# A change to a kernel

A Trainium2 kernel in raw Bass. Each change is traced through the code before it is run; then its result is given, and at the end why.

## The inputs

From the reference program:

~~~python
D_MODEL = 1024
BATCH = 1
SEQ = 512
DEPTH = 2
DEC_BATCH = 8
DEC_SEQ = 4
PAST_LEN = 1024
PAGE_SIZE = 128
N_AB_LAYERS = (DEPTH + 1) // 2
N_C_LAYERS = DEPTH // 2
N_HEADS_A = 8
HEAD_DIM_A = 64
ATTN_W = N_HEADS_A * HEAD_DIM_A
MOBA_BLOCK = 256
MOBA_TOPK = 3
Q_CHUNK = 32
CONV_CH = D_MODEL // 2
CONV_W = 3
IN_AB = 3 * ATTN_W + 3 * CONV_CH
CHUNK_C = 128
N_GROUPS_C = 8
C_WIDTH = D_MODEL
C_GROUP = C_WIDTH // N_GROUPS_C
D_FF = 4 * D_MODEL
EPS = 1e-6
kernel_name = "moba_shortconv_gmlp_hybrid_step"
_drawn_inputs = setup_inputs
def setup_inputs(seed: int = 0) -> dict:
    key = jax.random.key(seed)
    ks = jax.random.split(key, 24)
    n_pages = PAST_LEN // PAGE_SIZE
    n_used = DEC_BATCH * n_pages
    n_pool = n_used + n_used // 4
    page_table = jax.random.permutation(ks[0], n_pool)[:n_used].reshape(DEC_BATCH, n_pages).astype(jnp.int32)
    def nrm(k, shape, scale=1.0):
        return jax.random.normal(k, shape, jnp.float32) * scale
    return {
        "x_prompt": nrm(ks[1], (BATCH, SEQ, D_MODEL)),
        "x_sample": nrm(ks[2], (DEC_BATCH, DEC_SEQ, D_MODEL)),
        "cache_k": nrm(ks[3], (N_AB_LAYERS, n_pool, PAGE_SIZE, N_HEADS_A, HEAD_DIM_A)),
        "cache_v": nrm(ks[4], (N_AB_LAYERS, n_pool, PAGE_SIZE, N_HEADS_A, HEAD_DIM_A)),
        "state_conv": nrm(ks[5], (N_AB_LAYERS, DEC_BATCH, CONV_W - 1, CONV_CH)),
        "page_table": page_table,
        "c_prompt": nrm(ks[6], (BATCH, D_MODEL)),
        "c_sample": nrm(ks[7], (DEC_BATCH, D_MODEL)),
        "norm_g": 1.0 + nrm(ks[8], (DEPTH, 2, D_MODEL), 0.02),
        "w_ada": nrm(ks[9], (DEPTH, D_MODEL, 6 * D_MODEL), D_MODEL ** -0.5),
        "b_ada": nrm(ks[10], (DEPTH, 6 * D_MODEL), 0.02),
        "w_in_ab": nrm(ks[11], (N_AB_LAYERS, D_MODEL, IN_AB), D_MODEL ** -0.5),
        "conv_w": nrm(ks[12], (N_AB_LAYERS, CONV_W, CONV_CH), CONV_W ** -0.5),
        "w_out_ab": nrm(ks[13], (N_AB_LAYERS, ATTN_W + CONV_CH, D_MODEL), (ATTN_W + CONV_CH) ** -0.5),
        "w_in_c": nrm(ks[14], (N_C_LAYERS, D_MODEL, 2 * C_WIDTH), D_MODEL ** -0.5),
        "g_v": 1.0 + nrm(ks[15], (N_C_LAYERS, C_WIDTH), 0.02),
        "w_s": nrm(ks[16], (N_C_LAYERS, N_GROUPS_C, CHUNK_C, CHUNK_C), CHUNK_C ** -0.5),
        "b_s": 1.0 + nrm(ks[17], (N_C_LAYERS, N_GROUPS_C, CHUNK_C), 0.02),
        "w_out_c": nrm(ks[18], (N_C_LAYERS, C_WIDTH, D_MODEL), C_WIDTH ** -0.5),
        "w_ff1": nrm(ks[19], (DEPTH, D_MODEL, D_FF), D_MODEL ** -0.5),
        "w_ff2": nrm(ks[20], (DEPTH, D_FF, D_MODEL), D_FF ** -0.5),
        "g_final": 1.0 + nrm(ks[21], (D_MODEL,), 0.02),
    }
def setup_inputs(seed=0):
    import zlib
    import numpy as np
    out = dict(_drawn_inputs(seed))
    spreads = {}
    factors = {'g_v': 2.883, 'b_s': 7.503, 'g_final': 2.733}
    for name, (base, spread) in spreads.items():
        noise = np.random.default_rng([zlib.crc32(name.encode()), seed]).standard_normal(out[name].shape)
        drawn = base * np.exp(spread * noise) if base else spread * noise
        out[name] = __import__('jax').numpy.asarray(drawn.astype(out[name].dtype))
    for name, factor in factors.items():
        out[name] = (out[name] * factor).astype(out[name].dtype)
    return out
~~~

## The kernel

This version passes the check below. Parts that the changes do not touch are left out, as marked.

~~~python
import concourse.bass as bass
from concourse import mybir
from contextlib import ExitStack
import numpy as np
D = 1024
KC = D // 128
NH, HD = 8, 64
SEQ = 512
NB, NT = 8, 4
PAGE, NPAGES = 128, 8
PAST = PAGE * NPAGES
POOL_PAGES = 80
HALF = 256 + 16
LA = 3
# ... lines 15 to 18 left out
T_AB, T_OUT, T_FF0, T_C, T_OUTC, T_FF1, T_END = 0, 24, 32, 96, 112, 120, 184
def trunk_kernel(nc, a, out):
# ... lines 21 to 25 left out
    top = [16512]
    def place(name, shape, dt=f32, at=None):
        size = 4 * int(np.prod(shape[1:]))
        if at is None:
            at = top[0]
            top[0] += (size + 31) // 32 * 32
        return nc.alloc_sbuf_tensor_at(name, shape, dt, offset=at)
    raw = place("raw_panels", [128, 2, KC, 256])
    w_hi = place("w_hi", [128, WSLOTS, KC, 128], f32r)
    w_lo = place("w_lo", [128, WSLOTS, KC, 128], f32r)
# ... lines 36 to 41 stand in the diff
    pT = place("pT", [128, 8, 128], at=A0)
    k_tok = place("k_tok", [128, 4, 512], at=A0)
# ... lines 44 to 52 left out
    B0 = top[0]
    V0 = B0 + 2 * 17408
    ab = place("ab", [128, 24, 2, HALF])
# ... lines 56 to 64 left out
    ident = place("ident", [128, 128])
    ones = place("ones", [128, 128])
    dist = place("dist", [128, 512])
    head_mask = place("head_mask", [128, 512])
    own_bias = place("own_bias", [128, 16])
    slopes = place("slopes", [128, NH])
    rank4 = place("rank4", [128, 4])
    rep4 = place("rep4", [4, 32])
    blk_mask = place("blk_mask", [32, 32])
    tri = place("tri", [128, 128])
    vec_rows = place("vec_rows", [128, 128], at=B0 + 24576)
# ... lines 76 to 81 stand in the diff
    c_tr = place("c_tr", [128, KC, 9])
    adaT = place("adaT", [128, 96, 9])
    amod = place("amod", [128, KC, 9])
    eps_t = place("eps", [128, 1])
    past_off = place("past_off", [128, 4])
    slope_row = place("slope_row", [128, 1])
    cv_state = place("cv_state", [128, 4, 18])
    st_T = place("st_T", [128, 4, 16])
    rtmp = place("rtmp", [128, 2, 16])
    S0 = top[0]
# ... lines 92 to 109 left out
    k_row = place("k_row", [128, 256], at=S0 + 27968)
    assert S0 + 28992 <= 229344, S0
    dist_h = place("dist_h", [128, 512], at=S0)
    P = place("P", [128, 2, 1280], at=S0 + 2048)
# ... lines 114 to 120 stand in the diff
    gate_s = place("gate_s", [128, 2, 2, HALF], at=S0 + 20480)
    gated = place("gated", [128, 2, HALF], at=S0 + 24832)
    vst = place("vst", [128, 3, 5], at=S0 + 27008)
    y_smp = place("y_smp", [128, KC, 32], at=S0 + 21504)
    y_tok = place("y_tok", [128, 2, D], at=S0 + 13056)
    ctx = ExitStack()
    with ctx:
        G = [ctx.enter_context(nc.psum_tensor(f"gemm{i}", [128, 2, 512], f32)) for i in range(2)]
        XA = ctx.enter_context(nc.psum_tensor("aux_ps", [128, 2, 512], f32))
        ST = ctx.enter_context(nc.psum_tensor("stat_ps", [128, 2, 512], f32))
        AP, TP = XA[:, 0, :], XA[:, 1, :]
        def sem(name):
            return ctx.enter_context(nc.semaphore(name))
        raw_in = [sem("raw_in0"), sem("raw_in1")]
        hi_done, lo_done = sem("hi_done"), sem("lo_done")
# ... lines 136 to 144 stand in the diff
        norm = [{k: sem(f"norm{n}_{k}") for k in ("mod", "sq", "acc", "st", "rs", "u", "s1", "s2", "hf", "hi", "h")}
                for n in range(4)]
        fin = {k: sem(f"fin_{k}") for k in ("sq", "acc", "st", "rs", "y", "tp", "cp")}
        out_done = sem("out_done")
        y_out = [sem("y_out0"), sem("y_out1")]
        tma_pe, tma_ev = sem("tma_pe"), sem("tma_ev")
        tmb_pe, tmb_ev = sem("tmb_pe"), sem("tmb_ev")
        st_in, gm_in, ws_in = sem("st_in"), sem("gm_in"), sem("ws_in")
        pg_in = [sem(f"pg_in{i}") for i in range(8)]
        page_free = sem("page_free")
        qz, q_rdy, kt_act, kt_dve, s_pe = sem("q_zero"), sem("q_rdy"), sem("kt_act"), sem("kt_dve"), sem("s_pe")
        sd, s_exp, p_pe, p_act, o2_pe = sem("s_dve"), sem("s_exp"), sem("p_pe"), sem("p_act"), sem("o2_pe")
        a_s, a_d, a_exp, a_tp, a_ev, a_ev2, a_o, a_out, mix_hi, mix_rdy = (sem(n) for n in (
            "att_scores", "att_dve", "att_exp", "att_tp", "att_ev", "att_ev_dve", "att_o", "att_out", "mix_hi", "mix_rdy"))
        cv, cv_pe, cv_ev = sem("conv_pool"), sem("conv_pe"), sem("conv_ev")
        w_pe, w_dve, v_rows, v_pe, v_act, v_dve, g_pe, g_s, g_hi, g_lo = (sem(n) for n in (
# ... lines 161 to 169 left out
        BANKS = [G[0][:, 0, :], G[0][:, 1, :], G[1][:, 0, :], G[1][:, 1, :]]
# ... lines 171 to 174 left out
        def tok(buf, c, tt):
            return buf[:, c, tt // 2, 128 * (tt % 2):128 * (tt % 2) + 128]
        QOFF = [0, 128, 384, 768]
        VB = [XA[:, :, :], ST[:, :, :]]
        SCB = [BANKS[2][:, 0:128], BANKS[3][:, 0:256], BANKS[2][:, 128:512], AP]
        PTO = [0, 512, 896, 1152]
        PTB = [TP, ST[:, 0, 0:384], BANKS[3][:, 256:512], ST[:, 0, 384:512]]
# ... lines 182 to 198 stand in the diff
        @block.sync
# ... lines 200 to 221 stand in the diff
                sp.dma_start(raw[:, slot, :, :], src).then_inc(raw_in[slot], 16)
            def two_panels(p, view, col, rows=None):
                for s in range(2):
# ... lines 225 to 231 stand in the diff
            sp.wait_ge(const_in, 16 * N_CONST)
            sp.wait_ge(norm[0]["h"], KC)
            def load_pages(m0, cache):
                _, page = nc.values_load_multi_w_load_instructions(pages_ix[0:1, ds(m0, 8)], engines=(mybir.EngineType.SP,),
                                                                   min_val=0, max_val=POOL_PAGES - 1)
                for s in range(8):
                    sp.wait_ge(page_free, m0 + s + 1)
# ... lines 239 to 273 left out
        def _(pool):
            def load_ada(c, slot, src, rows):
                pool.wait_ge(ada_used, c - 1)
                pool.dma_start(ada_w[:, slot, :], src).then_inc(ada_in[slot], 16)
            ada_v = [a["w_ada"][l].rearrange("(k p) (g n) -> g p k n", p=128, n=2048) for l in range(2)]
# ... lines 279 to 283 left out
            def norm_apply(nn):
                s = norm[nn]
                base = 48 * (nn // 2) + (0 if nn % 2 == 0 else 24)
                for c in range(KC):
                    pool.wait_ge(s["u"], c + 1)
                    if c >= 2:
                        pool.wait_ge(s["h"], c - 1)
                        pool.wait_ge(s["hi"], c - 1)
                    nc.gpsimd.tensor_tensor(bt(hf[:, c % 2, :, 256:272]), bt(uu[:, c % 2, :, 256:272]),
                                            per_row(amod[:, c, 1:9]), ALU.mult).then_inc(s["s1"], 1)
# ... lines 294 to 305 stand in the diff
                    load_ada(8 + 2 * j + s, s, ada_v[0][1, :, ds(2 * j + s, 1), :], None)
            for g in range(2):
                pool.wait_ge(tma_ev, g + 1)
                pool.dma_start(out["v_sample"][0, 4 * g:4 * g + 4].rearrange("b t h d -> (b t) (h d)"),
                               v_own[:, g, :]).then_inc(out_done, 16)
            for g in range(2):
# ... lines 312 to 325 stand in the diff
                n[0] += 1
                ins.then_inc(cv, 1)
            def after():
                pool.wait_ge(cv, n[0])
            def smp(ap):
                return ap.rearrange("p (h b) t -> p h b t", h=2)
            for ch in range(4):
# ... lines 333 to 342 left out
                for i in range(3):
                    dst = acc_cv if i == 0 else t_cv
# ... lines 345 to 394 left out
        def _(act):
            A = nc.scalar.activation
            def split_hi(u, slot):
                q, s = u
                act.wait_ge(raw_in[(s // 2) % 2], 16 * q + 16)
                if not (isinstance(q, int) and 4 * q + s < 4):
                    act.wait_ge(unit_done, UD0 + 4 * q + s - 3)
                A(w_hi[:, s, :, :], raw[:, (s // 2) % 2, :, 128 * (s % 2):128 * (s % 2) + 128], ACT.Copy).then_inc(hi_done, 1)
            def ahead(q, s):
                return (q + (s + LA) // 4, (s + LA) % 4)
# ... lines 405 to 408 left out
            def copy_out(t, slot, dst, idx):
                act.wait_ge(unit_done, UD0 + t + 1)
                A(dst[:, ds(idx, 1), :, :], G[slot][:, :, 0:HALF].unsqueeze(1), ACT.Copy).then_inc(psum_free, 1)
# ... lines 412 to 425 left out
            def square(s, m):
                if m == 0:
                    A(ssq[:, :, :], x[:, m, :, :], ACT.Square).then_inc(s["sq"], 1)
# ... lines 429 to 431 left out
                A(sq[:, m % 2, :, :], x[:, m, :, :], ACT.Square).then_inc(s["sq"], 1)
            def norm_rstd(s):
                act.wait_ge(s["st"], 1)
                A(lnt[:, :, :], ST[:, :, 0:HALF], ACT.Ln, bias=eps_t[:, 0:1], scale=1.0 / D).then_inc(s["rs"], 1)
                act.wait_ge(s["rs"], 1)
                A(rstd[:, :, :], lnt[:, :, :], ACT.Exp, scale=-0.5).then_inc(s["rs"], 1)
            def resid_and_squares(T, s, last=False, at=None):
                for m in range(KC):
# ... lines 440 to 442 left out
                    if not (last and t + LA >= T_END):
                        step_none(t // 4, t % 4)
                    if m >= 1:
                        act.wait_ge(psum_free, 2 + t)
# ... lines 447 to 453 stand in the diff
                    act.wait_ge(s["u"], c + 1)
                    if c >= 2:
                        act.wait_ge(s["h"], c - 1)
                    A(hf[:, c % 2, :, 0:256], uu[:, c % 2, :, 0:256], ACT.Identity,
                      bias=adaT[:, sh + c, 0:1], scale=amod[:, c, 0:1]).then_inc(s["hf"], 1)
# ... lines 459 to 464 stand in the diff
            A(c_tr[:, :, :], AP[:, 0:72].rearrange("p (k r) -> p k r", r=9), ACT.Copy).then_inc(act_c, 1)
# ... lines 466 to 488 stand in the diff
                        b, pg = n // 2 % 4, n % 2
                        act.wait_ge(page_free, 64 * g + 8 + n + 1)
                        act.wait_ge(s_pe, 4 * g + quarter) if quarter else None
                        A(kT[:, :, b, 128 * pg:128 * pg + 128], KTB[n % 3].rearrange("p (r n) -> p r n", r=4),
                          ACT.Copy).then_inc(kt_act, 1)
                    if quarter == 1:
                        split_hi(ahead(3 + g, 0), None)
                act.wait_ge(sd, SD0 + SD_STEPS * g + SD_EXP)
                A(s_sb[:, :], s_sb[:, :], ACT.Exp, bias=sm[:, 9:10], scale=SCALE, accum_out=sm[:, 10:11]).then_inc(s_exp, 1)
                copy_out(12 + 4 * g, 0, ab, 16 + 4 * g)
                for n in range(9):
                    act.wait_ge(p_pe, 9 * g + n + 1)
                    if n < 8:
                        A(pT[:, n, :], PTT[n % 3][:, 0:128], ACT.Copy).then_inc(p_act, 1)
                    else:
                        A(pT_own[:, :], PTT[n % 3][0:16, 0:128], ACT.Copy).then_inc(p_act, 1)
# ... lines 505 to 516 stand in the diff
                    sl = P[:, h % 2, QOFF[i]:QOFF[i] + 128 * (i + 1)]
                    A(sl, sl, ACT.Exp, bias=pm[:, h % 2, 4 + i:5 + i], scale=SCALE,
                      accum_out=pm[:, h % 2, 8 + i:9 + i]).then_inc(a_exp, 1)
            exps(0)
# ... lines 521 to 530 stand in the diff
                        act.wait_ge(a_o, h)
                    A(PT[:, PTO[j]:PTO[j] + 512 - 128 * j], PTB[j][:, 0:512 - 128 * j], ACT.Copy).then_inc(a_ev, 1)
                if h % 2:
                    act.wait_ge(a_o, h + 1)
                    A(ab[:, h // 2, :, 0:256], OUTB.rearrange("p (h n) -> p h n", h=2), ACT.Copy).then_inc(a_out, 1)
                for n in range(*MIX_AT.get(h, (0, 0))):
                    c = MIX[n]
                    if c >= 4:
                        act.wait_ge(cv, CV_STEPS * (c - 3))
                    else:
                        act.wait_ge(a_out, c + 1)
                    A(h_hi[:, c, :, :], mix_src(c), ACT.Copy).then_inc(mix_hi, 1)
            act.wait_ge(cv_pe, 2)
            A(cv_out[:, :], TP[0:18, :], ACT.Copy).then_inc(cv_ev, 1)
            act.wait_ge(out_done, 16 * 12)
            resid_and_squares(T_OUT, norm[1], at={7: lambda: ada_copy(2)})
            def ff(layer, T0, s_next):
# ... lines 548 to 613 left out
        def _(dve):
            V = nc.vector
            def split_lo(u):
                q, s = u
                dve.wait_ge(hi_done, 4 * q + s + 1)
                V.tensor_tensor(w_lo[:, s, :, :], raw[:, (s // 2) % 2, :, 128 * (s % 2):128 * (s % 2) + 128],
                                w_hi[:, s, :, :].bitcast(f32), ALU.subtract).then_inc(lo_done, 1)
            def ahead(q, s):
                return (q + (s + LA) // 4, (s + LA) % 4)
            def step_copy(q, s):
                split_lo(ahead(q, s))
            def step_relu(q, s, j, m):
# ... lines 626 to 633 left out
                V.tensor_tensor(hid_lo[:, ds(m, 1), :, :], ffv[:, :, :].unsqueeze(1),
                                hid_hi[:, ds(m, 1), :, :].bitcast(f32), ALU.subtract).then_inc(hid_rdy, 1)
            def step_resid(q, s, r, m, gate, last=False):
# ... lines 637 to 640 left out
                dve.wait_ge(psum_free, t + 2)
# ... lines 642 to 648 left out
                V.tensor_tensor(xs, xs, rtmp[:, :, :], ALU.add).then_inc(psum_free, 1)
            def ada_turn(g):
                dve.wait_ge(ada_tp, g + 1)
                for m in range(4):
                    ins = V.tensor_tensor(
                        adaT[:, ds(16 * g, 16), :].rearrange("p (j m) r -> p j m r", m=4)[:, :, m, :],
                        TP[:, 128 * m:128 * m + 128].rearrange("p (j r) -> p j r", j=4)[:, :, 0:9],
# ... lines 656 to 662 stand in the diff
                V.scalar_tensor_tensor(amod[:, :, :], adaT[:, base + 8:base + 16, :], 1.0,
                                       vec[:, 96 + 8 * nn:104 + 8 * nn].unsqueeze(2).broadcast_to([128, KC, 9]),
                                       ALU.add, ALU.mult).then_inc(s["mod"], 1)
                dve.wait_ge(s["mod"], 1)
                dve.wait_ge(s["rs"], 2)
                def front(c):
                    if c >= 2:
                        dve.wait_ge(s["hf"], c - 1)
                        dve.wait_ge(s["s1"], c - 1)
# ... lines 672 to 677 stand in the diff
                    V.tensor_tensor(h_lo[:, c, :, :], hf[:, c % 2, :, :], h_hi[:, c, :, :].bitcast(f32),
                                    ALU.subtract).then_inc(s["h"], 1)
            V.memset(cT[:, :, :], 0.0).then_inc(dve_init, 1)
# ... lines 681 to 685 left out
            V.reciprocal(c_exp[:, :, :], c_exp[:, :, :]).then_inc(dve_c, 1)
# ... lines 687 to 705 stand in the diff
            dve.wait_ge(qz, 1)
            with dve.Fori(0, 2) as g:
                base = SD0 + SD_STEPS * g
                n = [0]
                def did(ins):
                    n[0] += 1
                    ins.then_inc(sd, 1)
                def after():
                    dve.wait_ge(sd, base + n[0])
# ... lines 715 to 772 left out
                for hh in range(2):
                    rows = slice(64 * hh, 64 * hh + 64)
                    src = TP[rows, 0:128].rearrange("p (b h t) -> p b h t", b=4, h=8)
                    for pr in range(4):
# ... lines 777 to 783 stand in the diff
                ins.then_inc(a_d, 1)
# ... lines 785 to 811 left out
            normalise(0)
# ... lines 813 to 820 stand in the diff
                for j in (1, 3):
                    V.tensor_copy(PT[:, PTO[j]:PTO[j] + 512 - 128 * j], PTB[j][:, 0:512 - 128 * j]).then_inc(a_ev2, 1)
                if h + 1 < NH:
                    normalise(h + 1)
                for n in range(*MIX_AT.get(h, (0, 0))):
                    c = MIX[n]
                    dve.wait_ge(mix_hi, n + 1)
                    V.tensor_tensor(h_lo[:, c, :, :], mix_src(c), h_hi[:, c, :, :].bitcast(f32),
                                    ALU.subtract).then_inc(mix_rdy, 1)
            for m in range(KC):
                step_resid(T_OUT // 4 + m // 4, m % 4, m, m, 16)
            ada_turn(2)
            def ff(layer, T0, R0):
# ... lines 834 to 873 left out
            def v_norm(tt):
                m = 128 if tt < 4 else 32
                dve.wait_ge(v_act, 3 * tt + 3)
                dst = vn[:, tt, :] if tt < 4 else vns[:, :]
# ... lines 878 to 918 left out
        def _(pe):
            mm, tr = nc.tensor.matmul, nc.tensor.transpose
            def products(t, s, slot, k, rhs_hi, rhs_lo, first, last):
                for w, r in ((w_hi, rhs_hi), (w_hi, rhs_lo), (w_lo, rhs_hi)):
                    for half in range(2):
                        ins = mm(G[slot][:, half, 0:HALF], w[:, s, k, :], r[:, k, half, :],
                                 start=(first and w is w_hi and r is rhs_hi), stop=(last and w is w_lo))
                if last:
                    ins.then_inc(unit_done, 1)
            def unit(q, s, rhs_hi, rhs_lo, wait_k=None, slot=None, korder=range(KC)):
                t = 4 * q + s
                pe.wait_ge(lo_done, t + 1)
                pe.wait_ge(psum_free, t + 1 if slot is None else t + 2)
                for n, k in enumerate(korder):
                    if wait_k:
                        wait_k(n)
                    products(t, s, s % 2 if slot is None else slot, k, rhs_hi, rhs_lo, n == 0, n == KC - 1)
            def pair(q, rhs_hi, rhs_lo, wait_k, korder=range(KC)):
                t = 4 * q
                pe.wait_ge(lo_done, t + 2)
                pe.wait_ge(psum_free, t + 2)
                for n, k in enumerate(korder):
                    wait_k(n)
# ... lines 942 to 948 stand in the diff
                    ins = mm(AP[32 * j:32 * j + 32, :], cT[:, k, :], ada_w[:, k % 2, 512 * j:512 * j + 512],
                             start=(k == 0), stop=(k == KC - 1))
                ins.then_inc(ada_used, 1)
            def ada_turn(g):
                pe.wait_ge(ada_copied, g + 1)
                pe.wait_ge(ada_T, g)
                for m in range(4):
                    ins = tr(TP[:, 128 * m:128 * m + 128], ada_sb[:, 128 * m:128 * m + 128], ident[:, :])
                ins.then_inc(ada_tp, 1)
            def norm_stats(s):
                pe.wait_ge(s["acc"], 6)
                pe.wait_ge(s["sq"], 7)
                for half in range(2):
                    mm(ST[:, half, 0:HALF], ones[:, :], ssq[:, half, :], start=True, stop=False)
                pe.wait_ge(s["sq"], 8)
                for half in range(2):
                    ins = mm(ST[:, half, 0:HALF], ones[:, :], sq[:, 1, half, :], start=False, stop=True)
                ins.then_inc(s["st"], 1)
            pe.sem_inc(psum_free, 2)
            pe.sem_inc(page_free, 8)
# ... lines 969 to 981 stand in the diff
                    pe.wait_ge(x_cp, c - 1)
                    pe.wait_ge(x_cs, c - 1)
# ... lines 984 to 994 stand in the diff
                return lambda k: pe.wait_ge(norm[n]["h"], k + 1)
            def with_ada(g, T, rhs_hi, rhs_lo, wait_k, korder=range(KC)):
                ada_chunk(g, 0)
                ada_chunk(g, 1)
                pair(T // 4, rhs_hi, rhs_lo, wait_k, korder)
                for s in range(2, 8):
# ... lines 1001 to 1015 stand in the diff
                def quarter_scores(quarter):
# ... lines 1017 to 1024 left out
                for n in range(32):
                    slot = n % 8
                    pe.wait_ge(pg_in[slot], 128 * g + 16 * (n // 8) + 16)
# ... lines 1028 to 1033 left out
                    if n == 1:
                        pe.wait_ge(q_rdy, g + 1)
                        pe.wait_ge(sd, SD0 + SD_STEPS * g)
# ... lines 1037 to 1044 left out
                for n in range(9):
                    if n >= 3:
                        pe.wait_ge(p_act, 9 * g + n - 2)
                    if n < 8:
                        tr(PTT[n % 3][:, 0:128], s_sb[:, 128 * n:128 * n + 128], ident[:, :]).then_inc(p_pe, 1)
                    else:
                        tr(PTT[n % 3][0:16, 0:128], s_sb[:, PAST:], ident[:, :]).then_inc(p_pe, 1)
# ... lines 1052 to 1054 left out
                def v_page(n):
                    slot, j, b = n % 8, n // 4, n % 4
                    pe.wait_ge(pg_in[slot], 128 * g + 64 + 16 * (n // 8) + 16)
# ... lines 1058 to 1061 left out
                unit(3 + g, 1, h_hi, h_lo, lambda k: v_page(8 + k), slot=0)
                unit(3 + g, 2, h_hi, h_lo, lambda k: v_page(16 + k), slot=0)
                for n in range(24, 32):
                    v_page(n)
# ... lines 1066 to 1084 stand in the diff
                    pe.wait_ge(a_d, AD_STEPS * (h - 1) + 5)
                for i in range(4):
                    q = tok(ab, pr, i)[rows, :]
                    if i < 2:
                        mm(SCB[i], q, ab[rows, 4 + pr, 0, 0:128 * (i + 1)], start=True, stop=True)
                    elif i == 2:
                        mm(SCB[i][:, 0:256], q, ab[rows, 4 + pr, 0, 0:256], start=True, stop=True)
# ... lines 1092 to 1103 stand in the diff
                for j in (1, 3, 0, 2):
                    for i in range(j, 4):
                        ins = tr(PTB[j][:, 128 * (i - j):128 * (i - j) + 128],
                                 P[:, h % 2, QOFF[i] + 128 * j:QOFF[i] + 128 * j + 128], ident[:, :])
# ... lines 1108 to 1110 left out
                if h % 2 == 0 and h:
                    pe.wait_ge(a_out, h // 2)
# ... lines 1113 to 1117 left out
            pe.wait_ge(cv, 4 * CV_STEPS)
            for ch in range(4):
                ins = tr(TP[0:18, 128 * ch:128 * ch + 128], cv_state[:, ch, :], ident[:, :])
            ins.then_inc(cv_pe, 1)
            with_ada(2, T_OUT, h_hi, h_lo, lambda n: pe.wait_ge(mix_rdy, n + 1), MIX)
# ... lines 1123 to 1166 left out
            def v_turn(tt):
# ... lines 1168 to 1171 left out
                for ch in range(KC):
                    m = 128 if tt < 4 else 32
                    src = tok(v_T, ch, tt) if tt < 4 else v_smp[:, ch, :]
# ... lines 1175 to 1215 left out
def kernel(x_prompt, x_sample, cache_k, cache_v, state_conv, page_table, c_prompt, c_sample, norm_g, w_ada, b_ada,
# ... lines 1217 to 1249 left out
    given = dict(x_prompt=x_prompt, x_sample=x_sample, cache_k=cache_k, cache_v=cache_v, state_conv=state_conv,
                 c_prompt=c_prompt, c_sample=c_sample, norm_g=norm_g, w_ada=w_ada, b_ada=b_ada, w_in_ab=w_in_ab,
                 conv_w=conv_w, w_out_ab=w_out_ab, w_in_c=w_in_c, g_v=g_v, w_s=w_s, b_s=b_s, w_out_c=w_out_c,
# ... lines 1253 to 1267 left out
~~~

## The check

Each version is built for the chip and then run in the instruction-level simulator with its race detector on. The run must end, and the outputs must be finite and agree with the reference within bounds. A version can fail by a data race, a semaphore race, a deadlock, NaN or inf, wrong values, a read of memory that it has not written, or a refusal by the build. The simulator fills memory that was never written with NaN and refuses most reads of bytes that still belong to an earlier tile.

## Change 1, to the kernel above

~~~diff
--- before.py
+++ after.py
@@ -36,6 +36,7 @@
     x = place("x_resid", [128, KC, 2, HALF])
     h_hi = place("h_hi", [128, KC, 2, HALF], f32r)
     h_lo = place("h_lo", [128, KC, 2, HALF], f32r)
+    ada_h = place("ada_early_h", [128, 4, 2048], at=top[0] - 2 * 17408)
     A0 = top[0]
     ada_w = place("ada_w", [128, 2, 2048])
     kT = place("kT_pages", [128, 4, 4, 256], at=A0)
@@ -76,6 +77,7 @@
     vec_rows2 = place("vec_rows2", [20, 128], at=B0 + 25088)
     vec = place("vec", [128, 148])
     pages_ix = place("pages_ix", [1, 128], i32)
+    ada_b = place("ada_early_b", [128, 2, 2048], at=B0 + 26624)
     c_rows = place("c_rows", [9, D], at=B0 + 20480)
     cT = place("cT", [128, KC, 32])
     c_exp = place("c_exp", [128, KC, 9])
@@ -114,7 +116,7 @@
     PT = place("PT", [128, 1280], at=S0 + 12288)
     v_tok = place("v_tok", [128, 4, 512], at=S0 + 17408)
     pm = place("pm", [128, 2, 16], at=S0 + 25600)
-    st_rows = place("st_rows", [16, 512], at=S0 + 25728)
+    st_rows = place("st_rows", [16, 512], at=B0 + 14 * 2176)
     cv_out = place("cv_out", [18, 512], at=S0 + 25728)
     vn = place("vn", [128, 4, D], at=S0)
     vns = place("vns", [32, D], at=S0 + 16384)
@@ -136,9 +138,10 @@
         unit_done = sem("unit_done")
         psum_free = sem("psum_free")
         res_tmp, relu_r, relu_hi, hid_rdy = sem("res_tmp"), sem("relu_r"), sem("relu_hi"), sem("hid_rdy")
+        ada0_in = [sem(f"ada0_in{k}") for k in range(KC)]
         ada_in = [sem("ada_in0"), sem("ada_in1")]
         ada_used, ada_copied, ada_tp, ada_T = sem("ada_used"), sem("ada_copied"), sem("ada_tp"), sem("ada_T")
-        c_in, const_in, x_in = sem("c_in"), sem("const_in"), sem("x_in")
+        c_in, vec_in, const_in, x_in = sem("c_in"), sem("vec_in"), sem("const_in"), sem("x_in")
         pe_c, pe_vec, act_c, dve_c, dve_init, dve_vec = (sem("pe_c"), sem("pe_vec"), sem("act_c"), sem("dve_c"),
                                                         sem("dve_init"), sem("dve_vec"))
         pe_x, x_cp, x_cs = sem("pe_x"), sem("x_cp"), sem("x_cs")
@@ -182,17 +185,19 @@
         OUTB = ST[:, 1, :]
         KTB = [BANKS[2], BANKS[3], TP]
         PTT = [TP, BANKS[2], BANKS[3]]
-        TMB = [BANKS[2], BANKS[3], AP, TP, ST[:, 0, :], ST[:, 1, :]]
+        TMA = [AP, TP, ST[:, 0, :], ST[:, 1, :]]
+        TMB = [BANKS[2], BANKS[3], ST[:, 0, :], ST[:, 1, :], TP, ST[:, 0, :], ST[:, 1, :], TP]
+        TMB_USED = {5: 3, 6: 4, 7: 5}
         SD_EXP, SD_P, SD_O2, SD_STEPS = 14, 16, 19, 27
         SD0 = UD0 = HR0 = 1
         AD_NEG, AD_STEPS = 6, 11
         CV_STEPS = 15
         N_STORES = 2 + 2 + 4 + 4 + 2 + 1
-        N_CONST = 17
+        N_CONST = 12
+        ADA0 = [ada_w[:, 0, :], ada_w[:, 1, :]] + [ada_h[:, i, :] for i in range(4)] + [ada_b[:, i, :] for i in range(2)]
         KV_OUT = 4
         MIX = [0, 1, 4, 2, 5, 6, 7, 3]
         MIX_AT = {5: (0, 2), 6: (2, 5), 7: (5, 8)}
-        UNIT_AT = {0: 0, 1: 1, 3: 2, 5: 3}
         def mix_src(c):
             return ab[:, c, :, :] if c < 4 else ab[:, 8 + c, :, :]
         block = ctx.enter_context(nc.Block())
@@ -200,22 +205,14 @@
         def _(sp):
             sp.dma_start(c_rows[0:1, :], a["c_prompt"]).then_inc(c_in, 16)
             sp.dma_start(c_rows[1:9, :], a["c_sample"]).then_inc(c_in, 16)
-            for dst, src in ((ident, "k_ident"), (vec_rows, None), (vec_rows2, None), (dist, "k_dist"),
-                             (head_mask, "k_head_mask"), (own_bias, "k_own_bias"), (slopes, "k_slopes"),
-                             (rank4, "k_rank4"), (k_row, "k_row"), (past_off, "k_past_off"),
-                             (slope_row, "k_slope_row"), (rep4, "k_rep4"), (blk_mask, "k_blk_mask"), (tri, "k_tri"),
-                             (pages_ix, "page_order")):
-                if dst is vec_rows:
-                    sp.dma_start(vec_rows[0:96, :], a["b_ada"].rearrange("l (c n) -> (l c) n", n=128)).then_inc(const_in, 16)
-                    sp.dma_start(vec_rows[96:128, :], a["norm_g"].rearrange("l s (c n) -> (l s c) n", n=128)).then_inc(const_in, 16)
-                elif dst is vec_rows2:
-                    sp.dma_start(vec_rows2[0:8, :], a["g_final"].rearrange("(c n) -> c n", n=128)).then_inc(const_in, 16)
-                    sp.dma_start(vec_rows2[8:20, :], a["conv_w"].rearrange("l w (c n) -> (l w c) n", n=128)).then_inc(const_in, 16)
-                else:
-                    sp.dma_start(dst[:, :], a[src]).then_inc(const_in, 16)
+            sp.dma_start(ident[:, :], a["k_ident"]).then_inc(c_in, 16)
             for tt in range(4):
                 sp.dma_start(x_tok[:, tt, :], a["x_prompt"][0, 128 * tt:128 * tt + 128, :]).then_inc(x_in, 16)
             sp.dma_start(xs_tok[:, :], a["x_sample"].rearrange("b t n -> (b t) n")).then_inc(x_in, 16)
+            sp.dma_start(vec_rows[0:96, :], a["b_ada"].rearrange("l (c n) -> (l c) n", n=128)).then_inc(vec_in, 16)
+            sp.dma_start(vec_rows[96:128, :], a["norm_g"].rearrange("l s (c n) -> (l s c) n", n=128)).then_inc(vec_in, 16)
+            sp.dma_start(vec_rows2[0:8, :], a["g_final"].rearrange("(c n) -> c n", n=128)).then_inc(vec_in, 16)
+            sp.dma_start(vec_rows2[8:20, :], a["conv_w"].rearrange("l w (c n) -> (l w c) n", n=128)).then_inc(vec_in, 16)
             def load_panel(p, slot, src, wait=True):
                 if wait:
                     sp.wait_ge(lo_done, 2 * p - 2)
@@ -225,7 +222,13 @@
                     src = view[:, :, ds(col + 256 * s, 256)] if rows is None else view[:, ds(rows, KC), ds(col + 256 * s, 256)]
                     load_panel(p + s, s, src)
             load_panel(0, 0, panel["in_ab"][:, :, 0:256], wait=False)
+            sp.wait_ge(ada0_in[6], 16)
             load_panel(1, 1, panel["in_ab"][:, :, 256:512], wait=False)
+            for dst, src in ((dist, "k_dist"), (head_mask, "k_head_mask"), (own_bias, "k_own_bias"), (slopes, "k_slopes"),
+                             (rank4, "k_rank4"), (k_row, "k_row"), (past_off, "k_past_off"),
+                             (slope_row, "k_slope_row"), (rep4, "k_rep4"), (blk_mask, "k_blk_mask"), (tri, "k_tri"),
+                             (pages_ix, "page_order")):
+                sp.dma_start(dst[:, :], a[src]).then_inc(const_in, 16)
             with sp.Fori(1, 3) as i:
                 two_panels(2 * i, panel["in_ab"], 512 * i)
             two_panels(6, panel["in_ab"], 2048)
@@ -294,12 +297,13 @@
                     pool.wait_ge(s["s1"], c + 1)
                     nc.gpsimd.tensor_tensor(bt(hf[:, c % 2, :, 256:272]), bt(hf[:, c % 2, :, 256:272]),
                                             per_row(adaT[:, base + c, 1:9]), ALU.add).then_inc(s["s2"], 1)
-            for c in range(2):
-                pool.dma_start(ada_w[:, c, :], ada_v[0][0, :, c, :]).then_inc(ada_in[c], 16)
+            pool.wait_ge(c_in, 48)
+            for k in range(KC):
+                pool.dma_start(ADA0[k], ada_v[0][0, :, k, :]).then_inc(ada0_in[k], 16)
             for m in range(1, 7):
                 add_squares(norm[0], m)
-            for c in range(2, KC + 2):
-                load_ada(c, c % 2, ada_v[0][c // 8, :, c % 8, :], None)
+            for c in (8, 9):
+                load_ada(c, c % 2, ada_v[0][1, :, c % 8, :], None)
             norm_apply(0)
             with pool.Fori(1, 4) as j:
                 for s in range(2):
@@ -312,14 +316,13 @@
                 pool.wait_ge(tma_ev, g + 3)
                 pool.dma_start(out["k_sample"][0, 4 * g:4 * g + 4].rearrange("b t h d -> (b t) (h d)"),
                                k_own[:, g, :]).then_inc(out_done, 16)
-            pool.wait_ge(sd, SD0 + 2 * SD_STEPS)
             pool.dma_start(st_rows[:, :], a["state_conv"][0].rearrange("b r n -> (b r) n")).then_inc(st_in, 16)
             for tt in range(4):
                 pool.wait_ge(tmb_ev, tt + 1)
-                pool.dma_start(out["v_prompt"][0, tt].rearrange("p h d -> p (h d)"), v_tok[:, tt, :]).then_inc(out_done, 16)
+                pool.dma_start(out["k_prompt"][0, tt].rearrange("p h d -> p (h d)"), k_tok[:, tt, :]).then_inc(out_done, 16)
             for tt in range(4):
                 pool.wait_ge(tmb_ev, tt + 5)
-                pool.dma_start(out["k_prompt"][0, tt].rearrange("p h d -> p (h d)"), k_tok[:, tt, :]).then_inc(out_done, 16)
+                pool.dma_start(out["v_prompt"][0, tt].rearrange("p h d -> p (h d)"), v_tok[:, tt, :]).then_inc(out_done, 16)
             pool.wait_ge(cv_ev, 1)
             n = [0]
             def did(ins):
@@ -447,7 +450,7 @@
                         square(s, m - 1)
                 act.wait_ge(psum_free, 2 + T + KC)
                 square(s, KC - 1)
-            def norm_apply(nn):
+            def norm_apply(nn, between=None):
                 s = norm[nn]
                 sh = 48 * (nn // 2) + (0 if nn % 2 == 0 else 24)
                 for c in range(KC):
@@ -459,6 +462,8 @@
                     act.wait_ge(s["hf"], c + 1)
                     act.wait_ge(s["s2"], c + 1)
                     A(h_hi[:, c, :, :], hf[:, c % 2, :, :], ACT.Copy).then_inc(s["hi"], 1)
+                    if between and c == 5:
+                        between()
             act.wait_ge(pe_c, 1)
             act.wait_ge(dve_init, 3)
             A(c_exp[:, :, :], AP[:, 0:72].rearrange("p (k r) -> p k r", r=9), ACT.Exp, scale=-1.0).then_inc(act_c, 1)
@@ -466,23 +471,23 @@
             for c in range(KC):
                 act.wait_ge(pe_x, c + 1)
                 A(x[:, c, :, 256:272], G[c % 2][:, 1, 0:32].rearrange("p (h n) -> p h n", h=2), ACT.Copy).then_inc(x_cs, 1)
-            for u in range(LA):
-                split_hi((0, u), None)
             for c in range(KC):
                 act.wait_ge(x_cp, c + 1)
                 act.wait_ge(x_cs, c + 1)
                 square(norm[0], c)
+            split_hi((0, 0), None)
+            split_hi((0, 1), None)
             norm_rstd(norm[0])
             ada_copy(0)
-            norm_apply(0)
+            norm_apply(0, lambda: split_hi((0, 2), None))
             for t in range(12):
-                if t == 7:
+                if t == 9:
                     ada_copy(1)
                 step_copy(t // 4, t % 4, t)
             for i in range(4):
                 act.wait_ge(tma_pe, i + 1)
                 dst = v_own if i < 2 else k_own
-                A(dst[:, i % 2, :], TMB[2 + i][0:16, :], ACT.Copy).then_inc(tma_ev, 1)
+                A(dst[:, i % 2, :], TMA[i][0:16, :], ACT.Copy).then_inc(tma_ev, 1)
             with act.Fori(0, 2) as g:
                 for quarter in range(4):
                     for n in range(8 * quarter, 8 * quarter + 8, 2):
@@ -505,12 +510,13 @@
                 for s in range(1, 4):
                     split_hi(ahead(3 + g, s), None)
                     copy_out(12 + 4 * g + s, 0, ab, 16 + 4 * g + s)
-            act.wait_ge(cv_pe, 1)
-            A(st_T[:, :, :].rearrange("p c r -> p (c r)"), AP[:, 0:64], ACT.Copy).then_inc(cv_ev, 1)
             for i in range(8):
+                if i == 4:
+                    act.wait_ge(cv_pe, 1)
+                    A(st_T[:, :, :].rearrange("p c r -> p (c r)"), AP[:, 0:64], ACT.Copy).then_inc(cv_ev, 1)
                 act.wait_ge(tmb_pe, i + 1)
-                dst = v_tok if i < 4 else k_tok
-                A(dst[:, i % 4, :], TMB[i % 6], ACT.Copy).then_inc(tmb_ev, 1)
+                dst = k_tok if i < 4 else v_tok
+                A(dst[:, i % 4, :], TMB[i], ACT.Copy).then_inc(tmb_ev, 1)
             def exps(h):
                 act.wait_ge(a_d, AD_STEPS * h + AD_NEG)
                 for i in range(4):
@@ -521,10 +527,10 @@
             for h in range(NH):
                 if h + 1 < NH:
                     exps(h + 1)
-                if h in UNIT_AT:
-                    s = UNIT_AT[h]
-                    split_hi(ahead(5, s), None)
-                    copy_out(20 + s, 0, ab, 12 + s)
+                if h % 2 == 0:
+                    split_hi(ahead(5, h // 2), None)
+                else:
+                    copy_out(20 + h // 2, 0, ab, 12 + h // 2)
                 for n, j in enumerate((0, 2)):
                     act.wait_ge(a_tp, 4 * h + 3 + n)
                     if h:
@@ -656,7 +662,7 @@
                         vec[:, ds(16 * g, 16)].rearrange("p (j m) -> p j m", m=4)[:, :, m].unsqueeze(2).broadcast_to([128, 4, 9]),
                         ALU.add)
                 ins.then_inc(ada_T, 1)
-            def norm_apply(nn, groups):
+            def norm_apply(nn, groups, between=None):
                 s = norm[nn]
                 base = 48 * (nn // 2) + (0 if nn % 2 == 0 else 24)
                 dve.wait_ge(ada_T, groups)
@@ -672,6 +678,8 @@
                     V.tensor_tensor(uu[:, c % 2, :, :], x[:, c, :, :], rstd[:, :, :], ALU.mult).then_inc(s["u"], 1)
                 front(0)
                 for c in range(KC):
+                    if between and c == 6:
+                        between()
                     if c + 1 < KC:
                         front(c + 1)
                     dve.wait_ge(s["hi"], c + 1)
@@ -687,19 +695,19 @@
             dve.wait_ge(dve_c, 2)
             dve.wait_ge(dve_init, 3)
             V.tensor_tensor(cT[:, :, 0:9], c_tr[:, :, :], c_exp[:, :, :], ALU.mult).then_inc(dve_c, 1)
-            dve.wait_ge(pe_vec, 1)
-            V.tensor_copy(vec[:, :], TP[:, 0:148]).then_inc(dve_vec, 1)
             for c in range(KC):
                 dve.wait_ge(pe_x, c + 1)
                 V.tensor_copy(x[:, c, :, 0:256], G[c % 2][:, 0, :].rearrange("p (h n) -> p h n", h=2)).then_inc(x_cp, 1)
-            for u in range(LA):
-                split_lo((0, u))
+            dve.wait_ge(pe_vec, 1)
+            V.tensor_copy(vec[:, :], TP[:, 0:148]).then_inc(dve_vec, 1)
+            split_lo((0, 0))
+            split_lo((0, 1))
             dve.wait_ge(dve_vec, 1)
             ada_turn(0)
-            norm_apply(0, 1)
+            norm_apply(0, 1, lambda: split_lo((0, 2)))
             for t in range(12):
                 step_copy(t // 4, t % 4)
-                if t == 7:
+                if t == 9:
                     ada_turn(1)
             dve.wait_ge(psum_free, 2 + 12)
             V.memset(q_bd[:, :, :], 0.0).then_inc(qz, 1)
@@ -777,7 +785,6 @@
                         did(V.tensor_scalar(ab[rows, pr, ds(g, 1), 256:272].rearrange("p a (b t) -> p (a b) t", t=NT),
                                             src[:, :, 2 * pr + hh, :], 1.0, None, ALU.mult))
                 assert n[0] == SD_STEPS, n
-            dve.wait_ge(tmb_ev, 8)
             nd = [0]
             def did(ins):
                 nd[0] += 1
@@ -813,8 +820,8 @@
             for h in range(NH):
                 if h + 1 < NH:
                     maxima(h + 1)
-                if h in UNIT_AT:
-                    split_lo(ahead(5, UNIT_AT[h]))
+                if h % 2 == 0:
+                    split_lo(ahead(5, h // 2))
                 dve.wait_ge(a_tp, 4 * h + 2)
                 if h:
                     dve.wait_ge(a_o, h)
@@ -942,7 +949,7 @@
                     for s in range(2):
                         products(t + s, s, s, k, rhs_hi, rhs_lo, n == 0, n == KC - 1)
             def ada_chunk(g, k, first=False):
-                pe.wait_ge(ada_in[k % 2], 64 * g + 16 * (k // 2) + 16)
+                pe.wait_ge(ada_in[k % 2], 64 * (g - 1) + 16 * (k // 2) + 16)
                 if k == 0:
                     pe.wait_ge(ada_copied, g)
                 for j in range(4):
@@ -969,13 +976,10 @@
             pe.sem_inc(unit_done, UD0)
             pe.sem_inc(hid_rdy, HR0)
             pe.sem_inc(sd, SD0)
-            pe.wait_ge(c_in, 32)
-            pe.wait_ge(const_in, 16 * N_CONST)
+            pe.wait_ge(c_in, 48)
             for k in range(KC):
                 ins = tr(AP[:, 9 * k:9 * k + 9], c_rows[:, 128 * k:128 * k + 128], ident[0:9, 0:9])
             ins.then_inc(pe_c, 1)
-            tr(TP[:, 0:128], vec_rows[:, :], ident[:, :])
-            tr(TP[:, 128:148], vec_rows2[:, :], ident[0:20, 0:20]).then_inc(pe_vec, 1)
             pe.wait_ge(x_in, 80)
             for c in range(KC):
                 if c >= 2:
@@ -984,11 +988,19 @@
                 for tt in range(4):
                     tr(G[c % 2][:, 0, 128 * tt:128 * tt + 128], x_tok[:, tt, 128 * c:128 * c + 128], ident[:, :])
                 tr(G[c % 2][:, 1, 0:32], xs_tok[:, 128 * c:128 * c + 128], ident[0:32, 0:32]).then_inc(pe_x, 1)
+            pe.wait_ge(vec_in, 64)
+            tr(TP[:, 0:128], vec_rows[:, :], ident[:, :])
+            tr(TP[:, 128:148], vec_rows2[:, :], ident[0:20, 0:20]).then_inc(pe_vec, 1)
             pe.wait_ge(dve_init, 3)
-            norm_stats(norm[0])
             pe.wait_ge(dve_c, 3)
             for k in range(KC):
-                ada_chunk(0, k)
+                pe.wait_ge(ada0_in[k], 16)
+                for j in range(4):
+                    ins = mm(AP[32 * j:32 * j + 32, :], cT[:, k, :], ADA0[k][:, 512 * j:512 * j + 512],
+                             start=(k == 0), stop=(k == KC - 1))
+                ins.then_inc(ada_used, 1)
+                if k == 4:
+                    norm_stats(norm[0])
             pe.wait_ge(dve_vec, 1)
             ada_turn(0)
             def from_norm(n):
@@ -1001,15 +1013,19 @@
                     ada_chunk(g, s)
                     unit(T // 4 + s // 4, s % 4, rhs_hi, rhs_lo, None, None, korder)
                 ada_turn(g)
-            with_ada(1, T_AB, h_hi, h_lo, from_norm(0))
-            for s in range(4):
-                unit(2, s, h_hi, h_lo)
+            pair(0, h_hi, h_lo, from_norm(0))
+            for t in range(2, 12):
+                if t < 10:
+                    ada_chunk(1, t - 2)
+                unit(t // 4, t % 4, h_hi, h_lo)
+                if t == 9:
+                    ada_turn(1)
             pe.wait_ge(psum_free, 2 + 12)
             pe.wait_ge(ada_T, 2)
             for i in range(4):
                 c0, g = (8, i) if i < 2 else (4, i - 2)
                 for ch in range(4):
-                    ins = tr(TMB[2 + i][0:16, 128 * ch:128 * ch + 128], ab[:, c0 + ch, g, 256:272], ident[:, :])
+                    ins = tr(TMA[i][0:16, 128 * ch:128 * ch + 128], ab[:, c0 + ch, g, 256:272], ident[:, :])
                 ins.then_inc(tma_pe, 1)
             pe.wait_ge(tma_ev, 4)
             with pe.Fori(0, 2) as g:
@@ -1066,19 +1082,19 @@
                 unit(3 + g, 3, h_hi, h_lo, slot=0)
                 pe.wait_ge(sd, SD0 + SD_STEPS * g + SD_O2)
                 tr(TP[:, 0:128], o2[:, :, :].rearrange("p a d -> p (a d)"), ident[:, :]).then_inc(o2_pe, 1)
-            pe.wait_ge(st_in, 16)
-            for ch in range(4):
-                ins = tr(AP[:, 16 * ch:16 * ch + 16], st_rows[:, 128 * ch:128 * ch + 128], ident[0:16, 0:16])
-            ins.then_inc(cv_pe, 1)
-            pe.wait_ge(sd, SD0 + 2 * SD_STEPS)
+            for i in range(8):
+                if i == 4:
+                    pe.wait_ge(sd, SD0 + 2 * SD_STEPS)
+                    pe.wait_ge(st_in, 16)
+                    for ch in range(4):
+                        ins = tr(AP[:, 16 * ch:16 * ch + 16], st_rows[:, 128 * ch:128 * ch + 128], ident[0:16, 0:16])
+                    ins.then_inc(cv_pe, 1)
+                if i in TMB_USED:
+                    pe.wait_ge(tmb_ev, TMB_USED[i])
+                for ch in range(4):
+                    ins = tr(TMB[i][:, 128 * ch:128 * ch + 128], tok(ab, (4 if i < 4 else 8) + ch, i % 4), ident[:, :])
+                ins.then_inc(tmb_pe, 1)
             pe.wait_ge(cv_ev, 1)
-            for i in range(8):
-                if i >= 6:
-                    pe.wait_ge(tmb_ev, i - 5)
-                for ch in range(4):
-                    ins = tr(TMB[i % 6][:, 128 * ch:128 * ch + 128], tok(ab, (8 if i < 4 else 4) + ch, i % 4), ident[:, :])
-                ins.then_inc(tmb_pe, 1)
-            pe.wait_ge(tmb_ev, 8)
             def scores(h):
                 rows, pr = slice(64 * (h % 2), 64 * (h % 2) + 64), h // 2
                 if h:
@@ -1092,12 +1108,20 @@
                         mm(SCB[i][:, 256:384], q, ab[rows, 4 + pr, 1, 0:128], start=True, stop=True)
                     else:
                         mm(SCB[i], q, ab[rows, 4 + pr, :, 0:256], start=True, stop=True).then_inc(a_s, 1)
+            def half_unit(h):
+                s, k0 = h // 2, KC // 2 * (h % 2)
+                if k0 == 0:
+                    pe.wait_ge(lo_done, 20 + s + 1)
+                    pe.wait_ge(psum_free, 20 + s + 2)
+                for k in range(k0, k0 + KC // 2):
+                    products(20 + s, s, 0, k, h_hi, h_lo, k == 0, k == KC - 1)
             scores(0)
             for h in range(NH):
                 if h + 1 < NH:
                     scores(h + 1)
-                if h in UNIT_AT:
-                    unit(5, UNIT_AT[h], h_hi, h_lo, slot=0)
+                half_unit(h)
+                if h == 0:
+                    pe.wait_ge(tmb_ev, 8)
                 pe.wait_ge(a_d, AD_STEPS * (h + 1))
                 if h + 1 < NH:
                     pe.wait_ge(a_d, AD_STEPS * (h + 1) + 5)
~~~

### Trace

1. The diff, hunk by hunk.
- `ada_h` lies over `h_hi`/`h_lo`; `ada_b` lies at B0+26624, inside `ab`. `st_rows` moves to B0+14*2176.
- Semaphores `ada0_in[0..7]` and `vec_in` are new. `TMA`, an 8-entry `TMB` and `TMB_USED` appear. N_CONST goes from 17 to 12. `UNIT_AT` goes.
- SP: `ident` counts on c_in, vector rows on `vec_in`, and the constants load after panel 1.
- Pool: eight up-front ada loads, only chunks 8 and 9 in the ring, an earlier st_rows load, and k stored before v.
- ACT: splits are reordered, `between` is added, ada_copy(1) moves to t=9, `TMB` order changes, and unit 20-23 steps spread over h=0..7.
- DVE: the same moves; the `tmb_ev` 8 wait goes.
- PE: new ada counts, norm_stats after k=4, a new order of the token transposes, and `half_unit(h)`.

2. New buffers. `h_hi` and `h_lo` are 8*2*272*4 = 17408 bytes each, 34816 together. `ada_h` is 32768, so it fits exactly over them from the start of `h_hi`. `ada_b` spans B0+26624 to B0+43008, inside the 52224 bytes of `ab`. It lies beyond `vec_rows2`, which ends at B0+25600. PE reads all eight chunks before pair(0), so later `ab` copies follow through `unit_done`. ACT writes `h_hi` only after `ada_copy(0)`, whose waits are left out. DVE's `ada_turn(0)` waits `ada_tp`, which PE raises after those matmuls. The placement of `x_tok` is left out.

3. Counts on the load side. c_in takes three DMAs, wait 48. vec_in takes four, wait 64. The constant list has dist, head_mask, own_bias, slopes, rank4, k_row, past_off, slope_row, rep4, blk_mask, tri, pages_ix: 12, matching N_CONST. Every one of these waits is for the full sum; the Trainium skill on DMA engines warns that DMAs in flight that share a semaphore can fill each other's partial counts. PE no longer waits const_in, but SP waits it before the page loads, so everything after a `pg_in` wait is covered. Any DVE constant reads before that would be in left-out lines.

4. Does the ada ring still count? Chunks 8, 10, 12, 14 raise `ada_in[0]` to 16..64. `64 * (g - 1) + 16 * (k // 2) + 16` for g=1, k=0, 4, 6 gives 16, 48, 64. `load_ada(8)` waits ada_used 7 and `load_ada(9)` waits 8. PE reaches 8 after norm_stats, which needs `acc` 6, and Pool issues those adds before the loads. There is no cycle.

5. norm_apply(0) with `between`. ACT splits (0,2) after hi of c=5. DVE, at the top of c=6, waits hi_done 3, having already issued front(6). ACT c=5 needs only u 6, so both proceed. pair(0) needs lo_done 2, supplied before. At t=9, ACT waits ada_used 16. PE issues chunk 7 before unit 9 and needs unit 8 first, with chunk 15's load on `ada_in[1]`. DVE then waits `ada_tp` 2, raised after unit 9. This progresses.

6. Token transposes. i=0..3 write BANKS[2], BANKS[3], ST0, ST1 while DVE finishes sd steps 20 to 27, which read TP. The banks differ. At i=4 PE waits sd end before AP and TP. i=5 reuses ST0 after tmb_ev 3, i=6 ST1 after 4, and i=7 TP after 5. ACT raises `cv_ev` after copying i=0 and 1, so scores(0) may take BANKS[2], BANKS[3] and AP. TP and ST are not reused until `if h == 0: pe.wait_ge(tmb_ev, 8)`. DVE's lost wait: P spans S0+2048 to S0+12288, and `v_tok` starts at S0+17408, so they do not meet. `st_rows` occupies chunk 14 of `ab`; copy_out(22) writes it only after PE's `st_rows` transposes.

7. Units 20 to 23 in the attention loop. half_unit(0), (1) make unit 20; (2), (3) unit 21; (4), (5) unit 22; (6), (7) unit 23. The last `products` of each odd h raises unit_done, and ACT's `copy_out(20 + h // 2, ...)` at odd h consumes it. For h=6, PE waits lo_done 24 and psum_free 25. Unit 23's split was made at h=0 and copy_out(22) runs at h=5. These counts close.

8. What do those units read? `products(20 + s, s, 0, k, h_hi, h_lo, ...)` reads the normed activation in all eight chunks of `h_hi` and `h_lo`. Who overwrites it? `MIX_AT = {5: (0, 2), 6: (2, 5), 7: (5, 8)}` is unchanged. At h=5 ACT runs `A(h_hi[:, c, :, :], mix_src(c), ACT.Copy)` for c=0 and 1, guarded only by `act.wait_ge(a_out, c + 1)`. In the old code unit 23 ran at h=5, and ACT waited for it in copy_out(23) before the mix. Now copy_out at h=5 is for unit 22 only.

9. Is the write otherwise ordered against half_unit(6)? ACT at h=5 waits a_tp up to 24, a_o 6 and unit_done for 22. All are met by PE work that does not require half_unit(6). PE, for half_unit(6), waits psum_free 25, which ACT raises before its mix. Its scores(7) waits a_d 71, raised by maxima(6) at the start of DVE's h=5, before DVE's mix. No semaphore joins half_unit(6)'s reads of `h_hi[:, 0]` and `h_hi[:, 1]` to ACT's writes in either direction. The Trainium skill's overview says engines are independent processors with unsynchronised access being a hazard.

10. The same holds on DVE. At h=5 its mix step waits mix_hi 1 and 2, then writes `h_lo[:, 0]` and `h_lo[:, 1]`, which half_unit(6) also reads. At h=6 ACT mixes c=4, 2, 5, with half_unit(7) still to read k=4..7. Unit 23's output feeds `ab[:, 15]`, so values would be wrong too where the write lands first.

11. Weighing. Steps 2 to 6 show no fault on the printed lines. Steps 8 to 10 show a missing order that exists on every schedule, so the race detector should meet it before the outputs are compared. A deadlock is unlikely: mix for c=7 waits cv 60 after copy_out(23), which ACT issues earlier at h=7. The forecast is a data race on `h_hi`/`h_lo` between the mix writes and unit 23's matmul reads, with wrong values as its consequence.

Verdict before the run: it fails with a data race (chance of passing: 4 in 100).

### Result

The version failed with a data race.

~~~text
RaceCondition: Single-core race (core 0)
WRITE(h_hi_53) without proper synchronization with prior op READ(h_hi_53) which is PE instruction #1889, but this WRITE is only synchronized with PE instructions through #1879.
Prior Instruction I-8104 :  PE Matmult out=[dt.float32@gemm0_set:[[1024, 128], [1, 272]]] in=[dt.float32r@h_hi_53_set:[[4352, 128], [1, 272]], dt.float32r@w_lo_51_set+3072:[[4096, 128], [1, 128]]] start_tensor_calc=False stop_tensor_calc=False tile_size=(128, 128) tile_position=(0, 0) 
Current Instruction I-2443 : ACT Activation wait:S[att_out]>=1 out=[dt.float32r@h_hi_53_set:[[4352, 128], [1, 544]]] in=[dt.float32@ab_68_set:[[13056, 128], [1, 544]], 0, 1, 0] func=ActivationFunctionType.Copy  update:S[mix_hi]++1
~~~

## Trying a fix

Steps 8 and 9 found it: `w_lo` offset 3072 is slot 3, chunk 0, so PE #1889 belongs to `half_unit(6)`, beyond the synchronised #1879. All mixes must follow `copy_out(23)`; moving them keeps the spread units and cures step 10's `h_lo` too.

~~~diff
--- before.py
+++ after.py
@@ -198,5 +198,5 @@
         KV_OUT = 4
         MIX = [0, 1, 4, 2, 5, 6, 7, 3]
-        MIX_AT = {5: (0, 2), 6: (2, 5), 7: (5, 8)}
+        MIX_AT = {7: (0, 8)}
         def mix_src(c):
             return ab[:, c, :, :] if c < 4 else ab[:, 8 + c, :, :]
~~~

At h=7 `copy_out(23, ...)` waits for `unit_done` 25, raised after the last read of unit 23, and all eight ACT mixes follow it. DVE follows through `mix_hi`. The order and counts of `MIX` stay, and PE needs `mix_rdy` only after the loop, so no cycle appears. The remaining risk is a later fault in moved stores or overlaid buffers that the race hid, some of it behind left-out lines. Chance of passing: 88 in 100.

The patched version passed the check.

The pass bears out that the missing order was the fault; the patched version was not run on a chip. The patch cures it and keeps the spread units, giving up the overlap of the mixes with h=5 and h=6. "All mixes must follow" is too strong: chunks 0 to 3 are last read in `half_unit(6)`, so a wait on later PE work would serve c=0 and 1.

## Why change 1 failed

The deciding rule is in the code and the message: a write over bytes that another engine reads must be ordered after the last of those reads, by its own wait or through another engine's. Before the change, `UNIT_AT` ran unit 23 at h=5, and the wait in `copy_out(23)` stood ahead of the first mix. The Trainium skill's overview calls unsynchronised access by independent engines a real hazard, so on a chip, where the version was not run, unit 23 could read mixed activations.

The trace in hindsight. Step 8 decided it, with step 9 excluding any other order.

Step 1 is false in "only chunks 8 and 9 in the ring": the loop with `load_ada(8 + 2 * j + s, ...)` still loads chunks 10 to 15 there, as step 4 counts.

Step 2 is false in "so it fits exactly": the span is 34816 bytes and `ada_h` takes 32768, leaving 2048.

Step 5 is false in "ACT c=5 needs only u 6": it also waits `s["h"]` 4 and `s["s2"]` 6, both of which can be met before DVE's split, so its conclusion stands.

Steps 2 and 5 lean on left-out `ada_copy` lines. The patched version keeps the new layout and `half_unit`, so its simulator pass settles those doubts for the check only. Step 9 leans on left-out lines of `maxima`, and there the message bears it out. The message names only `h_hi`; the race on `h_lo` in step 10 is read from the code.

To carry over. When a matmul unit is split or moved to later loop trips, list every overwrite of its operands and check that each is still ordered, by its own wait or through another engine's, after the last matmul that reads the bytes it replaces. A wait for the previous unit does not give that order.
